# A change to a kernel

A Trainium2 kernel in raw Bass. Each change is traced through the code before it is run; then its result is given, and at the end why.

## The inputs

From the reference program:

~~~python
D_MODEL = 1024
BATCH = 1
SEQ = 256
DEPTH = 2
HEAD_DIM = 128
QBLOCK = 128
A_HEADS = 4
A_KV_RANK = 256
IDX_HEADS = 4
IDX_DIM = 64
DSA_TOPK = 256
B_HEADS = 4
CMP_LEN = 32
CMP_STRIDE = 16
SEL_BLOCK = 64
N_SEL = 8
WINDOW = 512
C_HEADS = 8
NUM_BUCKETS = 32
MAX_DISTANCE = 128
D_FF = 2816
N_EXPERTS = 8
TOP_K = 2
EXPERT_FF = 3584
RMS_EPS = 1e-6
NEG_BIG = -1e30
N_EVEN = (DEPTH + 1) // 2
N_ODD = DEPTH // 2
EVEN_SPLITS = (A_HEADS * HEAD_DIM, A_KV_RANK, IDX_HEADS * IDX_DIM, IDX_DIM, IDX_HEADS,
               B_HEADS * HEAD_DIM, 6 * HEAD_DIM, 3 * B_HEADS)
EVEN_IN = sum(EVEN_SPLITS)
MIX_EVEN = (A_HEADS + B_HEADS) * HEAD_DIM
MIX_ODD = C_HEADS * HEAD_DIM
kernel_name = 'hybrid_dsa_nsa_stickbreak_moe'
_drawn_inputs = setup_inputs
def setup_inputs(seed: int = 0) -> dict:
    key = jax.random.key(seed)
    ks = jax.random.split(key, 32)
    f32 = jnp.float32
    def nrm(k, shape, scale):
        return jax.random.normal(k, shape, f32) * scale
    def gain(k, shape):
        return 1.0 + 0.02 * jax.random.normal(k, shape, f32)
    hd = HEAD_DIM
    return {
        'x': nrm(ks[0], (BATCH, SEQ, D_MODEL), 1.0),
        'rel_bias': nrm(ks[1], (NUM_BUCKETS, A_HEADS + B_HEADS), 0.2),
        'ev_norm_mix': gain(ks[2], (N_EVEN, D_MODEL)),
        'ev_w_in': nrm(ks[3], (N_EVEN, D_MODEL, EVEN_IN), D_MODEL ** -0.5),
        'ev_kv_norm': gain(ks[4], (N_EVEN, A_KV_RANK)),
        'ev_w_uk': nrm(ks[5], (N_EVEN, A_KV_RANK, hd), A_KV_RANK ** -0.5),
        'ev_w_uv': nrm(ks[6], (N_EVEN, A_KV_RANK, hd), A_KV_RANK ** -0.5),
        'ev_cmp_pos': nrm(ks[7], (N_EVEN, 2, CMP_LEN, hd), 0.02),
        'ev_cmp_w1': nrm(ks[8], (N_EVEN, 2, CMP_LEN * hd, hd), (CMP_LEN * hd) ** -0.5),
        'ev_cmp_w2': nrm(ks[9], (N_EVEN, 2, hd, hd), hd ** -0.5),
        'ev_w_out': nrm(ks[10], (N_EVEN, MIX_EVEN, D_MODEL), MIX_EVEN ** -0.5),
        'ev_norm_ffn': gain(ks[11], (N_EVEN, D_MODEL)),
        'ev_w_gate': nrm(ks[12], (N_EVEN, D_MODEL, D_FF), D_MODEL ** -0.5),
        'ev_w_up': nrm(ks[13], (N_EVEN, D_MODEL, D_FF), D_MODEL ** -0.5),
        'ev_w_down': nrm(ks[14], (N_EVEN, D_FF, D_MODEL), D_FF ** -0.5),
        'od_norm_mix': gain(ks[15], (N_ODD, D_MODEL)),
        'od_w_qkv': nrm(ks[16], (N_ODD, D_MODEL, 3 * MIX_ODD), D_MODEL ** -0.5),
        'od_w_out': nrm(ks[17], (N_ODD, MIX_ODD, D_MODEL), MIX_ODD ** -0.5),
        'od_norm_ffn': gain(ks[18], (N_ODD, D_MODEL)),
        'od_w_router': nrm(ks[19], (N_ODD, D_MODEL, N_EXPERTS), D_MODEL ** -0.5),
        'od_w_gate': nrm(ks[20], (N_ODD, N_EXPERTS, D_MODEL, EXPERT_FF), D_MODEL ** -0.5),
        'od_w_up': nrm(ks[21], (N_ODD, N_EXPERTS, D_MODEL, EXPERT_FF), D_MODEL ** -0.5),
        'od_w_down': nrm(ks[22], (N_ODD, N_EXPERTS, EXPERT_FF, D_MODEL), EXPERT_FF ** -0.5),
        'final_norm': gain(ks[23], (D_MODEL,)),
    }
def setup_inputs(seed=0):
    import zlib
    import numpy as np
    out = dict(_drawn_inputs(seed))
    spreads = {}
    factors = {'ev_kv_norm': 8.0,
     'ev_cmp_pos': 4.459,
     'od_norm_ffn': 2.718,
     'final_norm': 8.401,
     'od_norm_mix': 3.641}
    for name, (base, spread) in spreads.items():
        noise = np.random.default_rng([zlib.crc32(name.encode()), seed]).standard_normal(out[name].shape)
        drawn = base * np.exp(spread * noise) if base else spread * noise
        out[name] = __import__('jax').numpy.asarray(drawn.astype(out[name].dtype))
    for name, factor in factors.items():
        out[name] = (out[name] * factor).astype(out[name].dtype)
    return out
~~~

## The kernel

This version passes the check below. Parts that the changes do not touch are left out, as marked.

~~~python
from contextlib import ExitStack
import numpy as np
import concourse.bass as bass
from concourse import mybir
F32 = mybir.dt.float32
F32R = mybir.dt.float32r
ALU = mybir.AluOpType
ACT = mybir.ActivationFunctionType
AX = mybir.AxisListType
P = 128
SEQ = 256
D = 1024
KD = D // P
T = SEQ // P
HD = 128
# ... lines 16 to 21 left out
CMP_LEN, CMP_STRIDE = 32, 16
NCMP = (SEQ - CMP_LEN) // CMP_STRIDE + 1
NCP = NCMP + 1
# ... lines 25 to 27 left out
NE = 8
# ... lines 29 to 32 left out
SCALE = HD ** -0.5
W = 512
# ... lines 35 to 42 left out
UNIT = 2048
R = 6
# ... lines 45 to 50 stand in the diff
    half = NB // 2
    large = half + (np.log(np.maximum(dist, 1).astype(np.float32) / half)
# ... lines 53 to 73 left out
    for c, (_, w) in enumerate(MOE_CHUNKS):
# ... lines 75 to 91 left out
def build(nc, x_d, rel_bias, ev_norm_mix, ev_w_in, ev_kv_norm, ev_w_uk, ev_w_uv, ev_cmp_pos, ev_cmp_w1,
# ... lines 93 to 103 left out
    U_CMP = len(units)
# ... lines 105 to 107 left out
    U_WO = [0, 0]
    U_WO[0] = len(units)
# ... lines 110 to 113 left out
    U_FFN = len(units)
    gate_v, up_v = (w[0].rearrange("(k p) f -> p k f", k=KD) for w in (ev_w_gate, ev_w_up))
    for kind, c, q in ffn_order(FFN_CHUNKS):
# ... lines 117 to 120 left out
        else:
            v = gate_v if kind == "gate" else up_v
            ks = slice(4 * q, 4 * q + 4) if w == W else slice(0, KD)
# ... lines 124 to 130 stand in the diff
    U_MOE = len(units)
    moe_order, GATE_AT, UP_AT, DOWN_AT = moe_plan()
    PER = len(moe_order)
# ... lines 134 to 140 left out
    for n, (pieces, _, _) in enumerate(units):
# ... lines 142 to 147 left out
    def shape_of(n):
        if n < U_MOE:
            return units[n][1:]
        kind, c, _ = moe_order[(n - U_MOE) % PER]
# ... lines 152 to 167 left out
    with ExitStack() as ctx:
# ... lines 169 to 173 left out
        hi = sb("hi", [P, H, UNIT], F32R)
        lo = sb("lo", [P, H, UNIT], F32R)
        x = sb("x", [P, T, D])
        work = sb("work", [P, 4, D])
# ... lines 178 to 181 left out
        xT_hi = sb("xT_hi", [P, KD, SEQ], F32R)
        xT_lo = sb("xT_lo", [P, KD, SEQ], F32R)
        gain = sb("gain", [P, 2, D])
        arena_at = nc.sbuf_base
        sb("arena", [P, 2 * KD * SEQ])
        qT = nc.alloc_sbuf_tensor_at("qT", [P, 8, SEQ], F32, offset=arena_at)
        bias_kT = nc.alloc_sbuf_tensor_at("bias_kT", [P, 8, SEQ], F32, offset=arena_at + 4 * KD * SEQ)
        xT = nc.alloc_sbuf_tensor_at("xT", [P, KD, SEQ], F32, offset=arena_at)
# ... lines 190 to 201 left out
        ident = sb("ident", [P, P])
# ... lines 203 to 214 left out
        stat = sb("stat", [P, 8])
# ... lines 216 to 239 left out
        before = sb("before", [P, P])
# ... lines 241 to 249 left out
        root = sb("root", [P, 1])
        idle_sb = sb("idle_sb", [P, W], F32R)
        ps = ctx.enter_context(nc.psum_tensor("ps", [P, 8, W], F32))
# ... lines 253 to 259 left out
        v1 = kv[:, 0:T * D].rearrange("p (t d) -> p t d", t=T)
# ... lines 261 to 276 left out
        units_used = sem("units_used")
        x_loaded = [sem(f"x_loaded{t}") for t in range(T)]
        first_out_done = sem("first_out_done")
        gain_loaded = [sem(f"gain_loaded{i}") for i in range(5)]
# ... lines 281 to 284 left out
        var_ready = sem("var_ready")
        std_ready = sem("std_ready")
        xs_ready = sem("xs_ready")
        xT_done = sem("xT_done")
        xT_hi_ready = sem("xT_hi_ready")
# ... lines 290 to 297 left out
        proj_copied = sem("proj_copied")
# ... lines 299 to 331 left out
        x_added = sem("x_added")
        squares_done = sem("squares_done")
# ... lines 334 to 346 left out
        sums_copied = [sem(f"sums_copied{t}") for t in range(T)]
# ... lines 348 to 352 left out
        y_added = sem("y_added")
# ... lines 354 to 376 left out
        scatter_added = sem("scatter_added")
# ... lines 378 to 400 left out
        def key_bias(b):
            kind, t = BATCH[b]
            heads = slice(0, AH) if kind == "dsa" else slice(AH, AH + BH)
            if kind == "cmp":
                first = P * (1 - t) + CMP_LEN - 1
# ... lines 406 to 411 left out
        def out_bank(layer, t, n):
            return (2 * n if t else 3 + n) if layer == 0 else 6 - 2 * t + n
        def out_part(layer, u):
            return (u % 2, u // 2) if layer == 0 else (u // 2, u % 2)
        def batch_psum(b, n):
            if n > P:
                return score_psum(SCORE_BANK[b], n)
            return ps[:, SCORE_BANK[b], :].rearrange("p (h s) -> p h s", s=P)[:, :, 0:n]
        def probT_half(b):
# ... lines 421 to 426 stand in the diff
            a, b = shape_of(n)
# ... lines 428 to 432 left out
        def unit3(ring, n):
            a, b = shape_of(n)
            return unit(ring, n).rearrange("p (a b) -> p a b", a=a)
# ... lines 436 to 447 left out
        def dense_h(c):
# ... lines 449 to 455 stand in the diff
            return part[:, 4 * b:4 * b + 4, P * t:P * t + P]
        def result_row(i):
            return results[:, i, :]
# ... lines 459 to 462 left out
        def _(sp):
            for t in range(T):
                sp.dma_start(x[:, t, :], x_d[0, P * t:P * t + P, :]).then_inc(x_loaded[t], 16)
            for n, (pieces, a, b) in enumerate(units):
                if n >= R:
                    sp.wait_ge(lo_ready, n - R + 1)
                for src, d, cnt in pieces:
                    sp.dma_start(unit3(raw, n)[:, :, d:d + cnt], src).then_inc(raw_landed[n % R], 16)
# ... lines 471 to 486 left out
        gains = [ev_norm_mix[0], ev_norm_ffn[0], od_norm_mix[0], od_norm_ffn[0], final_norm]
        def row_to_all(row):
            return bass.AP(tensor=row.tensor, offset=row.offset, ap=[[0, P], [1, row.shape[0]]])
        @block.gpsimd
        def _(pool):
# ... lines 492 to 547 left out
            with pool.If(fits):
# ... lines 549 to 558 left out
                for i in range(2 * T):
                    pool.indirect_dma_start(result_row(i), None, result_d, bass.IndirectOffsetOnAxis(
# ... lines 561 to 567 stand in the diff
            def split(n, e=None):
                act.wait_ge(raw_landed[n % R], at(landed(n), e, 16 * PAIR // R))
                if n >= H:
                    act.wait_ge(units_used, at(frees_slot(n), e, PAIR))
                act.activation(unit(hi, n), unit(raw, n), ACT.Copy).then_inc(hi_ready, 1)
            def splits_to(n):
                while done[0] < n:
                    split(done[0])
                    done[0] += 1
            def norm_std(count, col=0):
# ... lines 578 to 601 stand in the diff
            act.dma_start(w2[:], ev_cmp_w2[0].rearrange("j p d -> p j d")).then_inc(small_loaded, 16)
            act.dma_start(kv_gain[:], row_to_all(ev_kv_norm[0])).then_inc(small_loaded, 16)
            act.dma_start(wr[:], od_w_router[0].rearrange("(k p) e -> p k e", k=KD)).then_inc(small_loaded, 16)
            act.dma_start(wr_gain[:], gains[3].rearrange("(k p) -> k p", k=KD)).then_inc(wr_gain_loaded, 16)
            act.dma_start(gain[:, 1, :], row_to_all(gains[1])).then_inc(gain_loaded[1], 16)
            splits_to(2)
            act.wait_ge(diag_done, 1)
            act.activation(diag_sb[:], ps[0:CH, 7, 0:SEQ + P], ACT.Copy).then_inc(diag_copied, 1)
            splits_to(H)
            def projected(n, ahead=2):
                splits_to(n + ahead)
                act.wait_ge(units_used, n)
            projected(2)
            act.activation(iqT, score_psum(0, SEQ)[:, 0:2, :], ACT.Copy).then_inc(proj_copied, 1)
# ... lines 616 to 693 left out
            act.activation(hid3, hid2, ACT.Exp, scale=-2.0 * (2.0 / np.pi) ** 0.5).then_inc(gelu_exp, 1)
# ... lines 695 to 698 left out
            act.activation(ckT[:, 0:NCMP], ps[:, CMP_BANK, 0:NCMP], ACT.Copy).then_inc(ckv_copied, 1)
            act.activation(cv[0:NCMP, :], ps[0:NCMP, CMP_BANK, HD:2 * HD], ACT.Copy).then_inc(ckv_copied, 1)
# ... lines 701 to 703 left out
            batch_probT(6)
# ... lines 705 to 711 stand in the diff
                def to(n):
                    splits_to(first + min(n, total))
# ... lines 714 to 719 left out
                for c, (g_end, u_end, d_end) in enumerate(ends):
                    w = chunks[c][1]
                    to(g_end + 2)
                    act.wait_ge(units_used, first + g_end)
                    for t in range(T):
# ... lines 725 to 727 left out
                        act.activation(work[:, 0, W * t:W * t + w], ps[:, 4 + (4 * c + t) % 3, 0:w], ACT.Silu)\
                            .then_inc(silu_done, 1)
# ... lines 730 to 744 stand in the diff
                if b >= 2:
                    act.wait_ge(sticks_done, b - 1)
                zt = score_psum(4 + 2 * (b % 2), n)
# ... lines 748 to 767 stand in the diff
                copy_probT(NBATCH + b, P * (t + 1), 0)
                if b + 2 < NSTICK:
                    sigmoids(b + 2)
# ... lines 771 to 773 left out
            act.activation(root[:], root[:], ACT.Sqrt)
            act.wait_ge(var_ready, VARS[3])
            act.activation(stat[:, 3:4], stat[:, 1:2], ACT.Sqrt).then_inc(std_ready, 1)
            def copy_sums(t, b):
                act.wait_ge(sums_turned, 2 * (1 - t) + b + 1)
                act.activation(xT_part(xT, t, b), xT_bank(t, b), ACT.Copy).then_inc(sums_copied[t], 1)
            copy_sums(1, 0)
            copy_sums(1, 1)
            copy_sums(0, 0)
            act.wait_ge(sum_ready, 2)
            act.activation(work[:, 0, :], x[:, 0, :], ACT.Square, accum_out=stat[:, 0:1]).then_inc(squares_done, 1)
            act.wait_ge(var_ready, VARS[3] + 1)
            act.activation(stat[:, 2:3], stat[:, 0:1], ACT.Sqrt).then_inc(std_ready, 1)
# ... lines 787 to 792 left out
            def gathered_high(e):
                for b in range(2):
                    act.wait_ge(gathered, 2 * e + b + 1)
                    act.activation(xg_hi[:, 4 * b:4 * b + 4, :], ps[:, 4 + b, :].rearrange("p (k s) -> p k s", k=4),
                                   ACT.Copy).then_inc(xg_hi_ready, 1)
            def y_copy(e):
                act.wait_ge(units_used, first_of(e + 1))
                if e:
                    act.wait_ge(y_stored, 16 * e)
                act.activation(y_out, ps[:, 0:2, :].rearrange("p a n -> p (a n)"), ACT.Copy).then_inc(y_copied, 1)
            def silu(e, c):
                w = MOE_CHUNKS[c][1]
                act.wait_ge(units_used, first_of(e) + UP_AT[c])
                if e or c:
                    act.wait_ge(g_h_done, NCH * e + c)
                act.activation(work[:, 0, 0:w], ps[:, 4:4 + w // W, :].rearrange("p a n -> p (a n)"), ACT.Silu)\
                    .then_inc(g_silu_done, 1)
            def g_hT_high(e, s):
# ... lines 811 to 822 stand in the diff
                done[0] = U_MOE + HM
# ... lines 824 to 857 left out
                act.activation(root[:], root[:], ACT.Sqrt)
                act.wait_ge(y_half_done, 1)
                act.wait_ge(y_stored, 16 * (NE - 1))
# ... lines 861 to 869 stand in the diff
                        while done[0] < min(k + 3, stop):
                            split(U_MOE + done[0], i)
                            done[0] += 1
                    for ep in range(2):
                        for c, (_, w) in enumerate(MOE_CHUNKS):
                            used(PER * ep + UP_AT[c])
                            act.wait_ge(units_used, at(first_of(ep) + UP_AT[c], i, PAIR))
# ... lines 877 to 890 left out
                with act.Fori(0, NE // 2 - 1) as i:
# ... lines 892 to 898 stand in the diff
            def link(ins):
                chain[0] += 1
                ins.then_inc(dve_chain, 1)
                dve.wait_ge(dve_chain, chain[0])
# ... lines 903 to 907 left out
            def splits_to(n):
                while done[0] < n:
                    split(done[0])
                    done[0] += 1
            def mean_square(i, t):
                dve.tensor_scalar(stat[:, t:t + 1], stat[:, t:t + 1], 1.0 / D, EPS, ALU.mult, ALU.add)\
                    .then_inc(var_ready, 1)
            def norm_first(i):
                t = TILES[i][0]
                link(dve.tensor_tensor_reduce(work[:, t, :], x[:, t, :], x[:, t, :], 1.0, 0.0, ALU.mult, ALU.add,
                                              stat[:, t:t + 1]))
                mean_square(i, t)
            def norm_tile(i, n):
                t = TILES[i][n]
                dve.wait_ge(std_ready, VARS[i] + n)
                link(dve.reciprocal(stat[:, 2 + t:3 + t], stat[:, 2 + t:3 + t]))
# ... lines 924 to 936 stand in the diff
                    dve.wait_ge(xT_hi_ready, 4 * i + 2 * n + b + 1)
                    dve.tensor_tensor(xT_part(xT_lo, t, b), xT_bank(t, b), xT_part(xT_hi, t, b).bitcast(F32),
                                      ALU.subtract).then_inc(xT_ready, 1)
            dve.memset(idle_sb[:].bitcast(F32), 0.0).then_inc(idle_ready, 1)
            dve.memset(root[:], 1.0)
            for part, fill in ((rlog, TAKEN), (rtop, TAKEN), (rgate, 0.0), (rpick, 0.0), (rplace, 0.0)):
                dve.memset(part[:], fill)
            dve.memset(blk[:, 4 * CMP_LEN * NCP:].bitcast(F32), 0.0)
# ... lines 945 to 954 stand in the diff
            dve.tensor_scalar(small[:, :, 0:4], small[:, :, 0:4], 0.5, None, ALU.mult).then_inc(small_copied, 1)
# ... lines 956 to 958 left out
            dve.tensor_tensor(wr[:], wr[:], gain_of, ALU.mult).then_inc(wr_ready, 1)
# ... lines 960 to 1112 left out
            normalise(7)
# ... lines 1114 to 1145 stand in the diff
                total = len(ffn_order(chunks))
                def to(n):
                    splits_to(first + min(n, total))
# ... lines 1149 to 1155 left out
                for c, (g_end, u_end, d_end) in enumerate(ends):
# ... lines 1157 to 1161 left out
                    dve.wait_ge(units_used, first + u_end)
                    for t in range(T):
# ... lines 1164 to 1166 left out
                            dve.wait_ge(hT_done, i - T + 1)
# ... lines 1168 to 1197 stand in the diff
                if b >= 2:
# ... lines 1199 to 1202 left out
                for h in range(4):
                    ins = dve.tensor_tensor_scan(pt[:, h, 0:n - 1][:, ::-1], lt[:, h, 1:n][:, ::-1],
                                                 ones[:, 0:n - 1], 1.0, ALU.mult, ALU.mult)
# ... lines 1206 to 1214 stand in the diff
                if b and b + 1 < NSTICK:
# ... lines 1216 to 1218 left out
            def add_half(t, n):
                xs = x[:, t, W * n:W * n + W]
                return dve.tensor_tensor(xs, xs, ps[:, out_bank(1, t, n), :], ALU.add)
            splits_to(U_WO[1] + 4)
            dve.wait_ge(units_used, U_WO[1] + 2)
            add_half(1, 0)
            add_half(0, 0)
            dve.wait_ge(first_out_done, 3)
            add_half(1, 1).then_inc(sum_ready, 1)
            dve.wait_ge(sum_ready, 1)
            norm_first(3)
            dve.wait_ge(units_used, U_WO[1] + 4)
            add_half(0, 1).then_inc(sum_ready, 1)
            dve.wait_ge(sums_turned, 4)
            dve.tensor_copy(xT_part(xT, 0, 1), xT_bank(0, 1)).then_inc(sums_copied[0], 1)
            norm_tile(3, 0)
            dve.wait_ge(squares_done, 4)
            mean_square(3, 0)
            norm_tile(3, 1)
# ... lines 1238 to 1265 left out
            def add_scattered(i, e):
                dve.wait_ge(scattered, i + 1)
                t = scatter_tile(i, e)
                xs = x[:, t, W * (i % 2):W * (i % 2) + W]
# ... lines 1270 to 1312 left out
            def gates_soft():
# ... lines 1314 to 1316 left out
                link(dve.tensor_tensor(gt, rexp[:], rpick[:, :, 0:NE], ALU.mult))
                link(dve.tensor_reduce(rsum[:], gt, AX.X, ALU.add))
# ... lines 1319 to 1335 stand in the diff
            before_branch, chain_at = done[0], chain[0]
# ... lines 1337 to 1441 left out
        def _(pe):
            def take(n, e=None):
                pe.wait_ge(lo_ready, at(n + 1, e, PAIR))
            def three(out, s_hi, s_lo, m_hi, m_lo, start, stop):
                pe.matmul(out, s_hi, m_hi, start=start, stop=False, skip_group_check=True)
                pe.matmul(out, s_hi, m_lo, start=False, stop=False, skip_group_check=True)
                return pe.matmul(out, s_lo, m_hi, start=False, stop=stop, skip_group_check=True)
            def project_T(first, blocks, bank, extra=None, norm=None, parts=(0, 1)):
                for q in parts:
                    n = first + q
                    take(n)
                    if norm is not None:
                        features(norm, q)
                    wh, wl = unit3(hi, n), unit3(lo, n)
                    for i in range(blocks):
                        out = ps[:, bank + i // 2, SEQ * (i % 2):SEQ * (i % 2) + SEQ]
                        cols = slice(P * i, P * i + P)
                        for k in range(4):
                            ins = three(out, wh[:, k, cols], wl[:, k, cols], xT_hi[:, 4 * q + k, :],
                                        xT_lo[:, 4 * q + k, :], q == 0 and k == 0 and i % 2 == 0, q == 1 and k == 3)
                    if extra:
                        c0, cn = extra
                        for t in range(T):
                            out = ps[:, bank + (blocks - 1) // 2, SEQ + cn * t:SEQ + cn * t + cn]
                            for k in range(4):
                                ts = slice(P * t, P * t + P)
                                ins = three(out, xT_hi[:, 4 * q + k, ts], xT_lo[:, 4 * q + k, ts],
                                            wh[:, k, c0:c0 + cn], wl[:, k, c0:c0 + cn], False, q == 1 and k == 3)
                    ins.then_inc(units_used, 1)
            def project(first, banks, parts=(0, 1)):
                for q in parts:
                    n = first + q
                    take(n)
                    wh, wl = unit3(hi, n), unit3(lo, n)
                    for t in range(T):
                        ts = slice(P * t, P * t + P)
                        for k in range(4):
                            ins = three(ps[:, banks[t], :], xT_hi[:, 4 * q + k, ts], xT_lo[:, 4 * q + k, ts],
                                        wh[:, k, :], wl[:, k, :], q == 0 and k == 0, q == 1 and k == 3)
                    ins.then_inc(units_used, 1)
            def transpose_tile(i, n):
                t = TILES[i][n]
                pe.wait_ge(xs_ready, 2 * i + n + 1)
                for b in range(2):
                    for k in range(4):
                        f = P * (4 * b + k)
                        ins = pe.transpose(ps[:, 2 * t + b, P * k:P * k + P], work[:, t, f:f + P], ident[:])
                    ins.then_inc(xT_done, 1)
            def features(i, q):
                pe.wait_ge(xT_ready, 4 * i + q + 3)
            def tile_features(i, n, q):
                pe.wait_ge(xT_ready, 4 * i + 2 * n + q + 1)
            def keep_busy(count, bank):
                for _ in range(count):
                    pe.matmul(ps[:, bank, :], idle_sb[:, 0:P], idle_sb[:], start=True, stop=True)
# ... lines 1497 to 1534 left out
            def compress(i):
# ... lines 1536 to 1539 left out
                wh, wl = unit3(hi, U_CMP + i), unit3(lo, U_CMP + i)
# ... lines 1541 to 1661 left out
            batch_values(7)
# ... lines 1663 to 1669 stand in the diff
                ends = bounds(chunks)
                cu = chunk_units(chunks)
# ... lines 1672 to 1677 left out
                def gate_or_up(c, i0, start_n):
                    w = chunks[c][1]
                    nk = UNIT // w
                    for q in range(cu[c][0]):
                        n = first + start_n + q
                        take(n)
                        wh, wl = unit3(hi, n), unit3(lo, n)
                        for t in range(T):
# ... lines 1686 to 1688 left out
                            ts = slice(P * t, P * t + P)
# ... lines 1690 to 1704 left out
                def down(c, start_n):
                    w = chunks[c][1]
                    pe.wait_ge(hT_ready, T * c + T)
                    for q in range(cu[c][1]):
                        n = first + start_n + q
                        take(n)
                        wh, wl = unit3(hi, n), unit3(lo, n)
                        for t in range(T):
                            ts = slice(P * t, P * t + P)
# ... lines 1714 to 1720 left out
                            if t == 0 and c == len(chunks) - 1 and q == cu[c][1] - 1:
                                ins.then_inc(first_out_done, 1)
                        ins.then_inc(units_used, 1)
                def first_gate():
                    for n in range(T):
                        ts = slice(P * n, P * n + P)
                        for q in range(2):
                            take(first + q)
                            tile_features(1, n, q)
# ... lines 1730 to 1741 stand in the diff
                    else:
# ... lines 1743 to 1745 left out
                    gate_or_up(c, 2, g_end)
# ... lines 1747 to 1767 stand in the diff
                for h in range(4):
                    hd = 4 * g + h
                    ins = pe.matmul(out[:, h, :], qT[:, hd, P * t:P * t + P], bias_kT[:, hd, 0:n], start=True, stop=True)
# ... lines 1771 to 1778 stand in the diff
                if b == 0:
                    pe.wait_ge(proj_copied, 13)
# ... lines 1781 to 1814 left out
            for t in TILES[3]:
                pe.wait_ge(sums_copied[t], 2)
                for k in range(KD):
# ... lines 1818 to 1824 stand in the diff
            pe.matmul(ps[:, 6, 16:24], before[:], pk[0], start=True, stop=True)
            pe.matmul(ps[:, 6, 24:32], before[:], pk[1], start=True, stop=False)
# ... lines 1827 to 1833 stand in the diff
                    pe.wait_ge(g_silu_done, NCH * e)
                    for k in range(KD):
# ... lines 1836 to 1858 left out
            def columns(e, base, c, bank, q):
# ... lines 1860 to 1863 left out
                wh, wl = unit3(hi, n), unit3(lo, n)
# ... lines 1865 to 1881 left out
            def down(e, c, *numbers):
                for q in numbers:
# ... lines 1884 to 1888 left out
                    wh, wl = unit3(hi, n), unit3(lo, n)
# ... lines 1890 to 1912 left out
            def pick_rows(e):
# ... lines 1914 to 1916 left out
                for t in range(T):
                    ins = pe.matmul(ps[:, 6, SEQ:SEQ + 1], place[:, t, :], token_id[:, t:t + 1],
# ... lines 1919 to 1925 stand in the diff
                    pe.wait_ge(xg_ready, 2 * e + 2)
# ... lines 1927 to 1960 left out
            with pe.Else():
# ... lines 1962 to 1965 left out
                with pe.Fori(0, NE // 2) as i:
                    for ep in range(2):
                        def dense_columns(c, base):
                            w = MOE_CHUNKS[c][1]
                            nk = UNIT // w
                            for q in range(KD // nk):
                                n = first_of(ep) + base + q
                                take(n, i)
                                wh, wl = unit3(hi, n), unit3(lo, n)
# ... lines 1975 to 2035 left out
~~~

## The check

Each version is built for the chip and then run in the instruction-level simulator with its race detector on. The run must end, and the outputs must be finite and agree with the reference within bounds. A version can fail by a data race, a semaphore race, a deadlock, NaN or inf, wrong values, a read of memory that it has not written, or a refusal by the build. The simulator fills memory that was never written with NaN and refuses most reads of bytes that still belong to an earlier tile.

## Change 1, to the kernel above

~~~diff
--- before.py
+++ after.py
@@ -45,6 +45,7 @@
 H = 3
 HM = 4
 FFN_CHUNKS = [(f, min(W, FF - f)) for f in range(0, FF, W)]
+QKV_ORDER = [4, 0, 1, 2, 3, 5]
 MOE_CHUNKS = [(0, W)] + [(f, 2 * W) for f in range(W, EFF, 2 * W)]
 def bucket_rows():
     dist = np.arange(SEQ)
@@ -124,7 +125,7 @@
             units.append(([(v[:, ks, f:f + w], 0, w)], UNIT // w, w))
     U_QKV = len(units)
     qkv_v = od_w_qkv[0].rearrange("(k p) n -> p k n", k=KD)
-    for g in range(3 * D // W):
+    for g in QKV_ORDER:
         units += k_units(qkv_v, [(W * g, 0, W)], W)
     U_WO[1] = len(units)
     units += out_units(od_w_out[0])
@@ -421,6 +422,7 @@
             return 1 if b in (1, 7) else 0
         def score_psum(first, n):
             return ps[:, first:first + 2, :].rearrange("p a (h s) -> p (a h) s", s=SEQ)[:, :, 0:n]
+        QKV_BANK = [4, 0, 2, 6, 4, 0]
         STICK = [(1, 0), (1, 1), (0, 0), (0, 1)]
         NSTICK = len(STICK)
         def unit(ring, n):
@@ -449,7 +451,7 @@
             return hd if c % 2 else work[:, 2:4, :]
         VARS = [1, 4, 6, 8, 10]
         STORES = [(1, 0, D), (0, 0, W), (0, W, W)]
-        TILES = [(0, 1), (0, 1), (0, 1), (1, 0)]
+        TILES = [(0, 1), (0, 1), (0, 1), (1, 0), (1, 0)]
         def xT_bank(t, b):
             return ps[:, 2 * t + b, :].rearrange("p (k s) -> p k s", k=4)
         def xT_part(part, t, b):
@@ -561,7 +563,6 @@
                         ap=rslot_id[:, i // 2, i % 2:i % 2 + 1], axis=0)).then_inc(results_landed[i], 16)
         @block.scalar
         def _(act):
-            act.dma_start(gain[:, 0, :], row_to_all(gains[0])).then_inc(gain_loaded[0], 16)
             act.dma_start(rel_sb[:], rel_bias).then_inc(buckets_loaded, 16)
             act.dma_start(bucket_sb[:], buckets_d).then_inc(buckets_loaded, 16)
             done = [0]
@@ -578,24 +579,29 @@
                 act.activation(root[:], root[:], ACT.Sqrt)
                 act.wait_ge(var_ready, count)
                 act.activation(stat[:, col + 2:col + 4], stat[:, col:col + 2], ACT.Sqrt).then_inc(std_ready, 1)
-            def norm_std_tiles(i, loaded):
-                act.activation(root[:], root[:], ACT.Sqrt)
-                for n, t in enumerate(TILES[i]):
-                    if n:
-                        act.wait_ge(*loaded)
-                        act.activation(work[:, t, :], x[:, t, :], ACT.Square, accum_out=stat[:, t:t + 1])\
-                            .then_inc(squares_done, 1)
-                    act.wait_ge(var_ready, VARS[i] + n)
-                    act.activation(stat[:, 2 + t:3 + t], stat[:, t:t + 1], ACT.Sqrt).then_inc(std_ready, 1)
-            def xT_high(i):
-                for n, t in enumerate(TILES[i]):
-                    for b in range(2):
-                        act.wait_ge(xT_done, 4 * i + 2 * n + b + 1)
-                        act.activation(xT_part(xT_hi, t, b), xT_bank(t, b), ACT.Copy).then_inc(xT_hi_ready, 1)
+            def xT_high(i, n):
+                t = TILES[i][n]
+                for b in range(2):
+                    act.wait_ge(xT_done, 4 * i + 2 * n + b + 1)
+                    act.activation(xT_part(xT_hi, t, b), xT_bank(t, b), ACT.Copy).then_inc(xT_hi_ready, 1)
+            def tile_root(i, n):
+                t = TILES[i][n]
+                act.wait_ge(var_ready, VARS[i] + n)
+                act.activation(stat[:, 2 + t:3 + t], stat[:, t:t + 1], ACT.Sqrt).then_inc(std_ready, 1)
+            def tile_squares(i, n, *whole):
+                t = TILES[i][n]
+                act.wait_ge(*whole)
+                act.activation(work[:, t, :], x[:, t, :], ACT.Square, accum_out=stat[:, t:t + 1]).then_inc(squares_done, 1)
             act.wait_ge(ones_ready, 1)
-            norm_std_tiles(0, (x_loaded[1], 16))
+            act.activation(root[:], root[:], ACT.Sqrt)
+            act.wait_ge(x_loaded[0], 16)
+            act.dma_start(gain[:, 0, :], row_to_all(gains[0])).then_inc(gain_loaded[0], 16)
+            tile_root(0, 0)
+            tile_squares(0, 1, x_loaded[1], 16)
+            tile_root(0, 1)
+            for n in range(T):
+                xT_high(0, n)
             splits_to(1)
-            xT_high(0)
             act.dma_start(pos_sb[:], ev_cmp_pos[0].rearrange("j l d -> l j d")).then_inc(small_loaded, 16)
             act.dma_start(wuk[:], ev_w_uk[0].rearrange("(k p) d -> p k d", k=2)).then_inc(small_loaded, 16)
             act.dma_start(wuv[:], ev_w_uv[0].rearrange("(k p) d -> p k d", k=2)).then_inc(small_loaded, 16)
@@ -705,7 +711,14 @@
             batch_probT(7)
             batch_heads(6)
             batch_heads(7)
+            splits_to(U_FFN + 1)
+            act.activation(root[:], root[:], ACT.Sqrt)
+            tile_root(1, 0)
             splits_to(U_FFN + H - 1)
+            xT_high(1, 0)
+            tile_squares(1, 1, x_added, 1)
+            tile_root(1, 1)
+            xT_high(1, 1)
             def ffn(chunks, first):
                 ends = bounds(chunks)
                 total = len(ffn_order(chunks))
@@ -730,15 +743,18 @@
                     if c:
                         hT_high(c - 1, 1)
                     to(d_end + 2)
+                    if c == len(chunks) - 1:
+                        splits_to(first + total + 1)
                     hT_high(c, 0)
                 hT_high(len(chunks) - 1, 1)
-                to(total)
-            norm_std_tiles(1, (x_added, 1))
-            xT_high(1)
             ffn(FFN_CHUNKS, U_FFN)
             splits_to(U_QKV + 2)
-            norm_std_tiles(2, (x_added, 2))
-            xT_high(2)
+            act.activation(root[:], root[:], ACT.Sqrt)
+            tile_root(2, 0)
+            xT_high(2, 0)
+            tile_squares(2, 1, x_added, 2)
+            tile_root(2, 1)
+            xT_high(2, 1)
             def sigmoids(b):
                 n = P * (STICK[b][0] + 1)
                 act.wait_ge(z_done, b + 1)
@@ -748,20 +764,21 @@
                 act.activation(logit_tile(b, n), zt, ACT.Sigmoid, scale=-1.0).then_inc(rest_ready, 1)
                 act.activation(zt, zt, ACT.Sigmoid).then_inc(beta_ready, 1)
             act.activation(root[:], root[:], ACT.Sigmoid)
-            for g in range(6):
-                if g >= 4:
-                    sigmoids(g - 4)
-                splits_to(U_QKV + 2 * g + 4)
-                act.wait_ge(units_used, U_QKV + 2 * g + 2)
+            for i, g in enumerate(QKV_ORDER):
+                if i == 5:
+                    sigmoids(0)
+                    sigmoids(1)
+                splits_to(U_QKV + 2 * i + 4)
+                act.wait_ge(units_used, U_QKV + 2 * i + 2)
                 if g < 2:
-                    act.activation(qT[:, 4 * g:4 * g + 4, :], score_psum(2 * g, SEQ), ACT.Copy, scale=SCALE)\
+                    act.activation(qT[:, 4 * g:4 * g + 4, :], score_psum(QKV_BANK[i], SEQ), ACT.Copy, scale=SCALE)\
                         .then_inc(proj_copied, 1)
                 elif g < 4:
-                    act.activation(bias_kT[:, 4 * g - 8:4 * g - 4, :], score_psum(2 * g, SEQ), ACT.Copy)\
+                    act.activation(bias_kT[:, 4 * g - 8:4 * g - 4, :], score_psum(QKV_BANK[i], SEQ), ACT.Copy)\
                         .then_inc(proj_copied, 1)
                 else:
-                    act.activation(v1[:, :, W * (g - 4):W * (g - 4) + W], ps[:, 2 * g - 8:2 * g - 6, :], ACT.Copy)\
-                        .then_inc(proj_copied, 1)
+                    act.activation(v1[:, :, W * (g - 4):W * (g - 4) + W], ps[:, QKV_BANK[i]:QKV_BANK[i] + 2, :],
+                                   ACT.Copy).then_inc(proj_copied, 1)
             splits_to(U_WO[1] + H)
             for b in range(NSTICK):
                 t, g = STICK[b]
@@ -811,12 +828,11 @@
                 act.wait_ge(g_hT_done, NSUB * e + s + 1)
                 act.activation(hT_hi[:, :, hT_slot(NSUB * e + s)], ps[:, 7, :].rearrange("p (j q) -> p j q", q=P),
                                ACT.Copy).then_inc(g_hT_hi_ready, 1)
-            def last_norm_std(added):
-                act.wait_ge(*added)
-                act.activation(work[:, 1, :], x[:, 1, :], ACT.Square, accum_out=stat[:, 1:2]).then_inc(squares_done, 1)
-                for n, (t, _, _) in enumerate(STORES[0:T]):
-                    act.wait_ge(var_ready, VARS[4] + n)
-                    act.activation(stat[:, 2 + t:3 + t], stat[:, t:t + 1], ACT.Sqrt).then_inc(std_ready, 1)
+            def last_norm_std(added, *whole):
+                tile_squares(4, 0, added, whole[0])
+                tile_root(4, 0)
+                tile_squares(4, 1, added, whole[1])
+                tile_root(4, 1)
             act.wait_ge(normed_stored, 16)
             fits = few(act)
             with act.If(fits):
@@ -861,9 +877,10 @@
                 act.activation(y_hi[:, 0:W], ps[:, 0, :], ACT.Copy).then_inc(y_hi_ready, 1)
                 act.wait_ge(units_used, U_END)
                 act.activation(y_hi[:, W:D], ps[:, 1, :], ACT.Copy).then_inc(y_hi_ready, 1)
-                last_norm_std((scatter_added, 2))
+                last_norm_std(scatter_added, 2, 4)
             with act.Else():
-                xT_high(3)
+                for n in range(T):
+                    xT_high(3, n)
                 def dense_pair(i, stop):
                     done = [HM]
                     def used(k):
@@ -892,7 +909,7 @@
                     dense_pair(i, PAIR + HM)
                 dense_pair(NE // 2 - 1, PAIR)
                 act.activation(root[:], root[:], ACT.Sqrt)
-                last_norm_std((y_added, NE + 1))
+                last_norm_std(y_added, NE + 1, NE + 1)
         @block.vector
         def _(dve):
             chain = [0]
@@ -924,13 +941,9 @@
                 dve.wait_ge(gain_loaded[i], 16)
                 dve.scalar_tensor_tensor(out=work[:, t, :], in0=x[:, t, :], scalar=stat[:, 2 + t:3 + t],
                                          in1=gain[:, i % 2, :], op0=ALU.mult, op1=ALU.mult).then_inc(xs_ready, 1)
-            def norm_rest(i, first_low=False):
-                norm_tile(i, 0)
+            def second_mean(i):
                 dve.wait_ge(squares_done, i + 1)
                 mean_square(i, TILES[i][1])
-                if first_low:
-                    xT_low(i, 0)
-                norm_tile(i, 1)
             def xT_low(i, n):
                 t = TILES[i][n]
                 for b in range(2):
@@ -945,10 +958,12 @@
             dve.memset(ones[:], 1.0).then_inc(ones_ready, 1)
             dve.wait_ge(x_loaded[0], 16)
             norm_first(0)
-            norm_rest(0)
-            splits_to(1)
+            norm_tile(0, 0)
+            second_mean(0)
+            norm_tile(0, 1)
             xT_low(0, 0)
             xT_low(0, 1)
+            splits_to(1)
             splits_to(4)
             dve.wait_ge(proj_copied, 2)
             link(dve.tensor_copy(small[:], ps[:, 1, SEQ:SEQ + 32].rearrange("p (t n) -> p t n", t=T)))
@@ -1114,32 +1129,22 @@
             splits_to(U_WO[0] + 3)
             batch_heads(6)
             batch_heads(7)
-            def add_out(layer, i):
-                splits_to(U_WO[layer] + 4)
-                if layer:
-                    dve.wait_ge(units_used, U_WO[layer] + 2)
-                    for t in (1, 0):
-                        xs = x[:, t, 0:W]
-                        link(dve.tensor_tensor(xs, xs, ps[:, out_bank(layer, t, 0), :], ALU.add))
-                dve.wait_ge(first_out_done, 1 + 2 * layer)
-                for n, t in enumerate(TILES[i]):
-                    if n and layer == 0:
-                        splits_to(U_FFN + 1)
-                    if n:
-                        dve.wait_ge(units_used, U_WO[layer] + 4)
-                    if layer == 0:
-                        xs = x[:, t, 0:W]
-                        link(dve.tensor_tensor(xs, xs, ps[:, out_bank(layer, t, 0), :], ALU.add))
-                    xs = x[:, t, W:D]
-                    ins = dve.tensor_tensor(xs, xs, ps[:, out_bank(layer, t, 1), :], ALU.add)
-                    if n:
-                        ins.then_inc(x_added, 1)
-                    else:
-                        link(ins)
-                        norm_first(i)
-            add_out(0, 1)
-            norm_rest(1, first_low=True)
+            def add_first_out(t):
+                xs = x[:, t, 0:W]
+                dve.tensor_tensor(xs, xs, ps[:, out_bank(0, t, 0), :], ALU.add)
+                xs = x[:, t, W:D]
+                return dve.tensor_tensor(xs, xs, ps[:, out_bank(0, t, 1), :], ALU.add)
+            splits_to(U_FFN + 1)
+            dve.wait_ge(first_out_done, 1)
+            link(add_first_out(0))
+            norm_first(1)
+            norm_tile(1, 0)
+            dve.wait_ge(units_used, U_WO[0] + 4)
+            add_first_out(1).then_inc(x_added, 1)
+            xT_low(1, 0)
             splits_to(U_FFN + H - 1)
+            second_mean(1)
+            norm_tile(1, 1)
             xT_low(1, 1)
             def ffn(chunks, first):
                 ends = bounds(chunks)
@@ -1168,30 +1173,29 @@
                         dve.tensor_tensor(work[:, 1, W * t:W * t + w], work[:, 0, W * t:W * t + w],
                                           ps[:, 4 + (4 * c + 2 + t) % 3, 0:w], ALU.mult).then_inc(h_done, 1)
                     to(d_end + 2)
+                    if c == len(chunks) - 1:
+                        splits_to(first + total + 1)
                     hT_low(c, 0)
                 hT_low(len(chunks) - 1, 1)
-                to(total)
-                splits_to(U_QKV + 1)
-                dve.wait_ge(first_out_done, 2)
-                for t in range(T):
-                    if t:
-                        dve.wait_ge(units_used, first + total)
-                    for n in range(2):
-                        xs = x[:, t, W * n:W * n + W]
-                        ins = dve.tensor_tensor(xs, xs, ps[:, 2 * t + n, :], ALU.add)
-                        if t and n == 0:
-                            ins.then_inc(y_added, 1)
-                    if t:
-                        ins.then_inc(x_added, 1)
-                    else:
-                        link(ins)
-                        norm_first(2)
+            def add_down(t):
+                for n in range(2):
+                    xs = x[:, t, W * n:W * n + W]
+                    ins = dve.tensor_tensor(xs, xs, ps[:, 2 * t + n, :], ALU.add)
+                    if t and n == 0:
+                        ins.then_inc(y_added, 1)
+                return ins
             ffn(FFN_CHUNKS, U_FFN)
-            norm_rest(2)
-            splits_to(U_QKV + 1)
+            splits_to(U_QKV + 2)
+            dve.wait_ge(first_out_done, 2)
+            link(add_down(0))
+            norm_first(2)
+            norm_tile(2, 0)
+            dve.wait_ge(units_used, U_QKV)
+            add_down(1).then_inc(x_added, 1)
             xT_low(2, 0)
+            second_mean(2)
+            norm_tile(2, 1)
             xT_low(2, 1)
-            splits_to(U_QKV + H - 1)
             def sticks(b):
                 t, g = STICK[b]
                 n = P * (t + 1)
@@ -1206,9 +1210,8 @@
                 link(ins)
                 dve.wait_ge(beta_ready, b + 1)
                 dve.tensor_tensor(pt, beta, pt, ALU.mult).then_inc(sticks_done, 1)
-            splits_to(U_QKV + 10)
+            splits_to(U_QKV + 12)
             sticks(0)
-            splits_to(U_QKV + 12)
             sticks(1)
             splits_to(U_WO[1] + H)
             for b in range(NSTICK):
@@ -1319,17 +1322,14 @@
                 link(dve.reciprocal(rsum[:], rsum[:]))
                 link(dve.tensor_tensor(gt, gt, rsum[:].unsqueeze(2).broadcast_to([P, T, NE]), ALU.mult))
             def last_norm():
-                dve.wait_ge(squares_done, 5)
-                mean_square(4, 1)
-                link(dve.tensor_tensor_reduce(work[:, 0, :], x[:, 0, :], x[:, 0, :], 1.0, 0.0, ALU.mult, ALU.add,
-                                              stat[:, 0:1]))
-                mean_square(4, 0)
                 dve.wait_ge(gain_loaded[4], 16)
-                for t, first, n in STORES:
-                    if first == 0:
-                        dve.wait_ge(std_ready, VARS[4] + 1 - t)
+                for n, (t, first, width) in enumerate(STORES):
+                    if n < T:
+                        dve.wait_ge(squares_done, 5 + n)
+                        mean_square(4, t)
+                        dve.wait_ge(std_ready, VARS[4] + n)
                         link(dve.reciprocal(stat[:, 2 + t:3 + t], stat[:, 2 + t:3 + t]))
-                    part = slice(first, first + n)
+                    part = slice(first, first + width)
                     dve.scalar_tensor_tensor(out=work[:, t, part], in0=x[:, t, part], scalar=stat[:, 2 + t:3 + t],
                                              in1=gain[:, 0, part], op0=ALU.mult, op1=ALU.mult).then_inc(out_ready, 1)
             fits = few(dve)
@@ -1663,7 +1663,6 @@
             for t in range(T):
                 for u in (2, 3):
                     project_out(0, u, t)
-            keep_busy(5, 6)
             transpose_tile(1, 0)
             keep_busy(4, 6)
             def ffn(chunks, first):
@@ -1730,12 +1729,12 @@
                             wh, wl = unit3(hi, first + q), unit3(lo, first + q)
                             for kk in range(4):
                                 k = 4 * q + kk
+                                if n == 0 and k == KD - 2:
+                                    transpose_tile(1, 1)
                                 ins = three(ps[:, 4 + n, :], xT_hi[:, k, ts], xT_lo[:, k, ts], wh[:, kk, :],
                                             wl[:, kk, :], k == 0, k == KD - 1)
                             if n:
                                 ins.then_inc(units_used, 1)
-                            elif q == 0:
-                                transpose_tile(1, 1)
                 for c, (g_end, u_end, d_end) in enumerate(ends):
                     if c:
                         gate_or_up(c, 0, g_end - cu[c][0])
@@ -1747,21 +1746,37 @@
                     if c:
                         down(c - 1, u_end)
                     transpose_h(c, 0)
+                last_up = 4 + (4 * (len(chunks) - 1) + 2) % 3
+                keep_busy(4, last_up)
                 transpose_h(len(chunks) - 1, 1)
+                keep_busy(3, last_up)
                 down(len(chunks) - 1, ends[-1][2])
             ffn(FFN_CHUNKS, U_FFN)
-            keep_busy(12, 5)
+            keep_busy(6, 7)
             transpose_tile(2, 0)
-            keep_busy(3, 5)
-            transpose_tile(2, 1)
-            keep_busy(5, 5)
-            for g in range(4):
-                project_T(U_QKV + 2 * g, 4, 2 * g, norm=2 if g == 0 else None)
+            keep_busy(4, 7)
+            for n in range(T):
+                ts = slice(P * n, P * n + P)
+                for q in range(2):
+                    take(U_QKV + q)
+                    tile_features(2, n, q)
+                    wh, wl = unit3(hi, U_QKV + q), unit3(lo, U_QKV + q)
+                    for k in range(4):
+                        if n == 0 and q == 1 and k == 2:
+                            transpose_tile(2, 1)
+                        ins = three(ps[:, QKV_BANK[0] + n, :], xT_hi[:, 4 * q + k, ts], xT_lo[:, 4 * q + k, ts],
+                                    wh[:, k, :], wl[:, k, :], q == 0 and k == 0, q == 1 and k == 3)
+                    if n:
+                        ins.then_inc(units_used, 1)
+            for i in range(1, 5):
+                if i == 4:
+                    pe.wait_ge(proj_copied, 8)
+                project_T(U_QKV + 2 * i, 4, QKV_BANK[i])
             def stick_scores(b):
                 t, g = STICK[b]
                 n = P * (t + 1)
                 if b == 0:
-                    pe.wait_ge(proj_copied, 11)
+                    pe.wait_ge(proj_copied, 12)
                 if b >= 2:
                     pe.wait_ge(sticks_done, b - 1)
                 out = score_psum(4 + 2 * (b % 2), n)
@@ -1771,8 +1786,7 @@
                 ins.then_inc(z_done, 1)
             stick_scores(0)
             stick_scores(1)
-            project(U_QKV + 8, (0, 1))
-            project(U_QKV + 10, (2, 3))
+            project(U_QKV + 10, (0, 1))
             for b in range(NSTICK):
                 t, g = STICK[b]
                 n = P * (t + 1)
@@ -1818,7 +1832,7 @@
                     ins = pe.matmul(ps[:, 6, NE * t:NE * t + NE], xT[:, k, P * t:P * t + P], wr[:, k, :],
                                     start=(k == 0), stop=(k == KD - 1))
                 ins.then_inc(logit_done, 1)
-            keep_busy(7, 5)
+            keep_busy(4, 5)
             pe.wait_ge(picks_ready, 1)
             pe.wait_ge(iota_ready, 4)
             pk = [rpick[:, t, 0:NE] for t in range(T)]
@@ -1827,7 +1841,7 @@
             pe.matmul(ps[:, 6, 24:32], ones[:, 0:P], pk[0], start=False, stop=True)
             pe.matmul(ps[:, 6, 32:40], ones[:, 0:P], pk[0], start=True, stop=False)
             pe.matmul(ps[:, 6, 32:40], ones[:, 0:P], pk[1], start=False, stop=True).then_inc(places_done, 1)
-            keep_busy(5, 5)
+            keep_busy(2, 5)
             def gather(e):
                 if e:
                     pe.wait_ge(rows_landed, 16 * e)
@@ -1919,7 +1933,7 @@
                                     start=(t == 0), stop=(t == T - 1))
                 ins.then_inc(picked_done, 1)
             gather(0)
-            keep_busy(8, 7)
+            keep_busy(6, 7)
             fits = few(pe)
             with pe.If(fits):
                 for e in range(NE):
~~~

### Trace

1. The hunks in order.
- `QKV_ORDER = [4, 0, 1, 2, 3, 5]` reorders the loading of the layer-1 QKV units.
- `QKV_BANK = [4, 0, 2, 6, 4, 0]` gives PSUM bank pairs by position. `TILES` gains a fifth entry (1, 0).
- Scalar start: the load of `gain[:, 0, :]` moves behind a wait on `x_loaded[0]`; `norm_std_tiles` splits into `tile_root` and `tile_squares`; `xT_high` takes a tile number.
- Scalar before the FFN: root, high part and squares are interleaved per tile. At the FFN end the splits move.
- Scalar QKV loop: position `i`, group `g`; both sigmoids come at `i == 5`. `last_norm_std` takes two wait values.
- Vector: `norm_rest` and `add_out` are replaced by `second_mean`, `add_first_out` and `add_down`; `norm_tile(1, 0)` now precedes the addition for tile 1. Splits move. `last_norm` uses the Scalar engine's squares for both tiles.
- PE: `keep_busy` counts and banks change; the second transposes move inside the first gate and into an unrolled first QKV group; waits become `proj_copied` 8 and 12.

2. Norm 0. Scalar runs sqrt(root) after `ones_ready`; root is memset before `ones` on the in-order Vector queue. `tile_root(0, 0)` waits `var_ready` 1, from `norm_first(0)`. Vector's `norm_tile(0, 0)` waits `std_ready` 1 and `gain_loaded[0]`, whose DMA was issued before `tile_root`. `second_mean(0)` waits `squares_done` 1, `norm_tile(0, 1)` waits `std_ready` 2. PE's `xT_done` reaches 4, `xT_high(0, n)` covers both tiles, and `xT_low` follows with `xT_hi_ready` 1 to 4. There is no cycle; `splits_to(1)` merely comes later on both engines.

3. First output projection of layer 0. Which banks hold the sums? `return (2 * n if t else 3 + n) if layer == 0 else 6 - 2 * t + n`. For layer 0, t=0 gives banks 3 and 4; t=1 gives banks 0 and 2. Vector now runs:
- `dve.wait_ge(first_out_done, 1)`, then `link(add_first_out(0))`, reading banks 3 and 4;
- `norm_first(1)`, then `norm_tile(1, 0)`, which ends with `.then_inc(xs_ready, 1)`. By the numbering of `transpose_tile` this is the third increment (1 and 2 came from norm 0);
- `dve.wait_ge(units_used, U_WO[0] + 4)`, then `add_first_out(1)`, reading banks 0 and 2.

4. What does PE do with banks 0 and 2 meanwhile? After the four `project_out(0, u, t)` calls it reaches `transpose_tile(1, 0)`: t = TILES[1][0] = 0, `pe.wait_ge(xs_ready, 2 * i + n + 1)` = 3. The output is `ps[:, 2 * t + b, P * k:P * k + P]`, so b=0 fills bank 0, columns 0 to 511, and b=1 fills bank 1. Bank 0 is exactly what `add_first_out(1)` reads in its first half, `out_bank(0, 1, 0)` = 0.

5. Could something still hold the transpose back until bank 0 has been read? The only wait in `transpose_tile` is `xs_ready` 3, and its increment comes from the instruction in front of the addition. The wait on `units_used` in between is on Vector's side and orders PE's projection before the read, not the read before the transpose. The following `x_added` increment is awaited by Scalar (`tile_squares(1, 1, x_added, 1)`), not by PE ahead of this transpose. No wait is printed between `project_out` and the transpose; the removed `keep_busy(5, 6)` was matmuls on bank 6, not a wait.

6. How did the previous version order it? `add_out(0, 1)` performed the additions for t=1 before `norm_rest` called `norm_tile(1, 0)`, so `xs_ready` 3 came after the read of bank 0 had been issued earlier on the same queue. The Trainium skill's VectorE page says the next operation does not start until the pipe is drained, and its PSUM page calls VectorE's queue strict FIFO. That order has been reversed here: the read now lies behind the increment that releases the write.

7. The consequence by the numbers: Vector adds bank 0 (512 fp32 per partition) into `x[:, 1, 0:512]`, while PE, released by `xs_ready` 3, writes four 128-column transposes of tile 0 into bank 0 on all partitions. The Trainium skill's PSUM page says that a TensorE write and a VectorE read in one bank × quadrant at once raise a collision. Even without overlap, a transpose landing first destroys the projection's sum. So the unordered pair exists on every schedule. Bank 2 is safe: `transpose_tile(1, 1)` waits `xs_ready` 4, which follows `squares_done` 2 and so `x_added` 1.

8. Does anything stop the run before that point? `splits_to(U_FFN + 1)` on Vector and Scalar needs only units that PE uses in the projection, on the usual ring distance; `frees_slot` is in left-out lines. `tile_root(1, 0)` waits `var_ready` 4, from `norm_first(1)`. The run reaches the place.

9. Second norm, same question for `add_down`. Tile 0 sits in banks 0 and 1, tile 1 in 2 and 3. `transpose_tile(2, 0)` writes banks 0 and 1 after `xs_ready` 5, behind `add_down(0)`. `transpose_tile(2, 1)` writes 2 and 3 after `xs_ready` 6, behind `add_down(1)` through `squares_done`. Here the banks match the tiles, so the reordered addition is harmless.

10. QKV banks. Before the loop `proj_copied` is 7, since the old wait for four copies was 11. Position 0 (v, banks 4 and 5) gives 8, positions 1 to 4 give 9 to 12. Position 4 reuses bank 4 after the wait on 8. `stick_scores(0)` writes bank 4 after 12, and `stick_scores(1)` writes bank 6, copied at 11. `project(U_QKV + 10, (0, 1))` reuses banks 0 and 1, copied by 9. Position 1 writes banks 0 and 1 only after `tile_features` up to `xT_ready` 12. Position 4's splits reach U_QKV+12, so PE's last units are available before Scalar's sigmoids block. All close.

11. Last norm: `VARS[4]` = 10, tile 1 first in both `TILES[4]` and `STORES`; `squares_done` 5 and 6 come from `tile_squares(4, 0)` and `(4, 1)`. The `scatter_added` increments are partly in left-out lines; nothing is concluded from them.

12. Weighing. The one certain fault is steps 3 to 7: PE's transposes into bank 0, released by `xs_ready` 3, against Vector's read of bank 0 in `add_first_out(1)`, with no semaphore between them. The race detector should report it in layer 0, before any output comparison could show wrong values. The forecast is a data race on PSUM bank 0.

Verdict before the run: it fails with a data race (chance of passing: 4 in 100).

### Result

The version failed with a data race.

~~~text
PsumBankConflict: PSUM bank conflict (core 0): DVE READ(ps) and the earlier PE WRITE(ps) both use PSUM bank 0, partitions 0-31, and nothing orders them: the earlier instruction is PE instruction #796 and engine DVE is only synchronized with PE instructions through #792.
Prior Instruction I-7073 :  PE Matmult out=[dt.float32@ps_set+384:[[4096, 128], [1, 128]]] in=[dt.float32@ident_set:[[128, 128], [1, 128]], dt.float32@work_set+384:[[4096, 128], [1, 128]]] start_tensor_calc=True stop_tensor_calc=True is_transpose=True tile_size=(128, 128) tile_position=(0, 0)  update:S[xT_done]++1
Current Instruction I-4039 : DVE TensorTensor wait:S[units_used]>=18 out=[dt.float32@x_set+1024:[[2048, 128], [1, 512]]] in=[dt.float32@x_set+1024:[[2048, 128], [1, 512]], dt.float32@ps_set:[[4096, 128], [1, 512]]] op=AluOpType.add 
~~~

## Trying a fix

Steps 3 to 7 found this. PE instruction #796 is the `transpose_tile(1, 0)` write; DVE's read, waiting `units_used` >= 18, is in `add_first_out(1)`. DVE is synchronized only through #792. A PE wait on `x_added` 1 supplies the missing order while keeping the early `norm_tile(1, 0)`.

~~~diff
--- before.py
+++ after.py
@@ -1664,4 +1664,5 @@
                 for u in (2, 3):
                     project_out(0, u, t)
+            pe.wait_ge(x_added, 1)
             transpose_tile(1, 0)
             keep_busy(4, 6)
~~~

`x_added` reaches 1 after Vector has read banks 0 and 2, so the transposes cannot meet either read. Vector needs only `units_used` from projections already issued, and `xT_low(1, 0)` stands behind the addition, so no cycle arises. The second `x_added` follows later PE work and is ordered after this wait. The remaining risk is a fault hidden so far in the reordered QKV part or the last norm, where aliases and several waits are left out. Chance of passing: 77 in 100.

The patched version passed the check.

The run confirms that a PE wait on `x_added` 1 closes the race, in the simulator only. The order is real, so the patch cures the fault and keeps the early `norm_tile(1, 0)`, but the transposes of tile 0 can no longer overlap the addition for tile 1. The wait also covers the read of bank 2, which they never write; an increment on the first half of `add_first_out(1)` would do (not run).

"Vector needs only `units_used`" is too narrow: before that addition it also waits `first_out_done` 1, `std_ready` and `gain_loaded[1]`.

## Why change 1 failed

The rule is in the message and on the Trainium skill's PSUM page: a TensorE write and a VectorE read of one bank × quadrant must be ordered. Before the change, `add_out(0, 1)` made both tiles' additions ahead of `norm_rest`, so queue order put the read first.

A run of the failing version on a chip could go wrong: the page gives `PSUM_COLLISION` and wrong reads on overlap, and an early transpose would overwrite the sum (not run).

The trace in hindsight. The trace's forecast was right, and by the real cause; steps 3 to 5 decide it, and step 7 draws the consequence.

Step 6 overstates a page in "the next operation does not start until the pipe is drained": the Trainium skill's VectorE page adds that an operation which is not held starts earlier. The verdict does not need it.

Step 8 partly rests on left-out lines (`frees_slot`), and step 5 on `project_out`, also left out; the message settles both as far as the failure needs. The patched version leaves the orders of steps 9 to 11 as they were and passes, so no fault that the check can see was hidden behind the first one.

To carry over. When a normalisation is moved ahead of the addition for another tile, list the PSUM banks that the transposes it releases will write. Check that every bank still to be read by the postponed addition is absent from that list, or make the transposes wait for that read.
